# A change to a kernel

A Trainium2 kernel in Tile. Each change is traced through the code before it is run; then its result is given, and at the end why.

## The reference

~~~python
import math
import jax, jax.numpy as jnp
from jax import lax
import numpy as np
D_MODEL = 1024
BATCH = 1
SEQ = 256
DEPTH = 2
N_HEADS = 4
HEAD_DIM = 64
V_DIM = 2 * HEAD_DIM
ATTN_QK = N_HEADS * 2 * HEAD_DIM
ATTN_V = N_HEADS * V_DIM
ROPE_THETA = 10000.0
Q_BLOCK = 128
CONV_CH = 512
CONV_K = 31
CONV_PAD = (CONV_K - 1) // 2
IN_SPLITS = (ATTN_QK, 2 * ATTN_QK, 2 * ATTN_QK + ATTN_V,
             2 * ATTN_QK + ATTN_V + 2 * CONV_CH)
IN_COLS = 2 * ATTN_QK + ATTN_V + 2 * CONV_CH + 2 * D_MODEL
D_FF = 2816
N_EXPERTS = 8
TOP_K = 2
D_EXPERT = 3584
N_DENSE = (DEPTH + 1) // 2
N_MOE = DEPTH // 2
PLE_DIM = 256
EPS = 1e-6
kernel_name = "hybrid_diffattn_conformer_moe_encoder"
def rms_norm(x, g):
    xf = x.astype(jnp.float32)
    y = xf * lax.rsqrt(jnp.mean(xf * xf, axis=-1, keepdims=True) + EPS)
    return (y * g.astype(jnp.float32)).astype(x.dtype)
def layer_norm(x, g, b):
    xf = x.astype(jnp.float32)
    mu = jnp.mean(xf, axis=-1, keepdims=True)
    xc = xf - mu
    y = xc * lax.rsqrt(jnp.mean(xc * xc, axis=-1, keepdims=True) + EPS)
    return (y * g.astype(jnp.float32) + b.astype(jnp.float32)).astype(x.dtype)
def rope_tables(seq, dtype):
    inv_freq = ROPE_THETA ** (-jnp.arange(0, HEAD_DIM, 2, dtype=jnp.float32) / HEAD_DIM)
    ang = jnp.arange(seq, dtype=jnp.float32)[:, None] * inv_freq[None, :]
    return jnp.cos(ang).astype(dtype), jnp.sin(ang).astype(dtype)
def apply_rope(t, cos, sin):
    t1, t2 = jnp.split(t, 2, axis=-1)
    c = cos[:, None, None, :]
    s = sin[:, None, None, :]
    return jnp.concatenate([t1 * c - t2 * s, t2 * c + t1 * s], axis=-1)
def diff_attention(q, k, v, lam):
    b, s = q.shape[0], q.shape[1]
    nb = s // Q_BLOCK
    qb = q.reshape(b, nb, Q_BLOCK, N_HEADS, 2, HEAD_DIM).transpose(1, 0, 2, 3, 4, 5)
    scale = HEAD_DIM ** -0.5
    def one_block(qi):
        sc = jnp.einsum('bqhcd,bkhcd->bhcqk', qi, k).astype(jnp.float32) * scale
        pr = jax.nn.softmax(sc, axis=-1)
        a = pr[:, :, 0] - lam * pr[:, :, 1]
        return jnp.einsum('bhqk,bkhe->bqhe', a.astype(v.dtype), v)
    o = lax.map(one_block, qb)
    return o.transpose(1, 0, 2, 3, 4).reshape(b, s, N_HEADS, V_DIM)
def conformer_conv(u, conv_w, conv_b, ln_g, ln_b, w_out):
    a, g = jnp.split(u, 2, axis=-1)
    z = a * jax.nn.sigmoid(g)
    z = lax.conv_general_dilated(
        z, conv_w[:, None, :], window_strides=(1,), padding=[(CONV_PAD, CONV_PAD)],
        dimension_numbers=('NWC', 'WIO', 'NWC'), feature_group_count=CONV_CH) + conv_b
    z = jax.nn.silu(layer_norm(z, ln_g, ln_b))
    return z @ w_out
def swiglu(h, w_gu, w_down):
    g, u = jnp.split(h @ w_gu, 2, axis=-1)
    return (jax.nn.silu(g) * u) @ w_down
def moe_swiglu(h, w_router, b_router, we_gu, we_down):
    b, s, d = h.shape
    t = h.reshape(b * s, d)
    logits = (t @ w_router).astype(jnp.float32) + b_router.astype(jnp.float32)
    top_v, top_i = lax.top_k(logits, TOP_K)
    top_w = jax.nn.softmax(top_v, axis=-1)
    combine = jnp.sum(jax.nn.one_hot(top_i, N_EXPERTS, dtype=jnp.float32) * top_w[..., None], axis=1)
    combine = combine.astype(h.dtype)
    out = jnp.zeros_like(t)
    for e in range(N_EXPERTS):
        out = out + combine[:, e:e + 1] * swiglu(t, we_gu[e], we_down[e])
    return out.reshape(b, s, d)
def setup_inputs(seed: int = 0) -> dict:
    key = jax.random.key(seed)
    ks = iter(jax.random.split(key, 40))
    def w(shape, fan_in):
        return jax.random.normal(next(ks), shape, jnp.float32) * (fan_in ** -0.5)
    def gain(shape):
        return 1.0 + 0.02 * jax.random.normal(next(ks), shape, jnp.float32)
    def bias(shape, scale=0.02):
        return scale * jax.random.normal(next(ks), shape, jnp.float32)
    return {
        "x": jax.random.normal(next(ks), (BATCH, SEQ, D_MODEL), jnp.float32),
        "p": jax.random.normal(next(ks), (DEPTH, BATCH, SEQ, PLE_DIM), jnp.float32),
        "g_mix": gain((DEPTH, D_MODEL)),
        "w_in": w((DEPTH, D_MODEL, IN_COLS), D_MODEL),
        "lam": 0.1 * jax.random.normal(next(ks), (DEPTH, 4, HEAD_DIM), jnp.float32),
        "g_subln": gain((DEPTH, V_DIM)),
        "w_attn_out": w((DEPTH, ATTN_V, D_MODEL), ATTN_V),
        "conv_w": w((DEPTH, CONV_K, CONV_CH), CONV_K),
        "conv_b": bias((DEPTH, CONV_CH)),
        "conv_ln_g": gain((DEPTH, CONV_CH)),
        "conv_ln_b": bias((DEPTH, CONV_CH)),
        "w_conv_out": w((DEPTH, CONV_CH, D_MODEL), CONV_CH),
        "w_o": w((DEPTH, D_MODEL, D_MODEL), D_MODEL),
        "g_ffn": gain((DEPTH, D_MODEL)),
        "w_ff_gu": w((N_DENSE, D_MODEL, 2 * D_FF), D_MODEL),
        "w_ff_down": w((N_DENSE, D_FF, D_MODEL), D_FF),
        "w_router": w((N_MOE, D_MODEL, N_EXPERTS), D_MODEL),
        "b_router": bias((N_MOE, N_EXPERTS), 0.01),
        "we_gu": w((N_MOE, N_EXPERTS, D_MODEL, 2 * D_EXPERT), D_MODEL),
        "we_down": w((N_MOE, N_EXPERTS, D_EXPERT, D_MODEL), D_EXPERT),
        "g_ple": gain((DEPTH, D_MODEL)),
        "w_ple_gate": w((DEPTH, D_MODEL, D_MODEL), D_MODEL),
        "w_ple_proj": w((DEPTH, PLE_DIM, D_MODEL), PLE_DIM),
        "g_final": gain((D_MODEL,)),
    }
def reference(x, p, g_mix, w_in, lam, g_subln, w_attn_out, conv_w, conv_b, conv_ln_g,
              conv_ln_b, w_conv_out, w_o, g_ffn, w_ff_gu, w_ff_down, w_router, b_router,
              we_gu, we_down, g_ple, w_ple_gate, w_ple_proj, g_final):
    b, s, _ = x.shape
    cos, sin = rope_tables(s, x.dtype)
    for i in range(DEPTH):
        h = rms_norm(x, g_mix[i])
        q, k, v, u, gl = jnp.split(h @ w_in[i], IN_SPLITS, axis=-1)
        q = apply_rope(q.reshape(b, s, N_HEADS, 2, HEAD_DIM), cos, sin)
        k = apply_rope(k.reshape(b, s, N_HEADS, 2, HEAD_DIM), cos, sin)
        v = v.reshape(b, s, N_HEADS, V_DIM)
        lam_init = 0.8 - 0.6 * math.exp(-0.3 * i)
        lf = lam[i].astype(jnp.float32)
        lam_full = (jnp.exp(jnp.sum(lf[0] * lf[1])) - jnp.exp(jnp.sum(lf[2] * lf[3]))
                    + lam_init)
        o = diff_attention(q, k, v, lam_full)
        o = rms_norm(o, g_subln[i]) * (1.0 - lam_init)
        attn_d = o.reshape(b, s, ATTN_V) @ w_attn_out[i]
        conv_d = conformer_conv(u, conv_w[i], conv_b[i], conv_ln_g[i], conv_ln_b[i],
                                w_conv_out[i])
        ga, gc = jnp.split(gl, 2, axis=-1)
        x = x + (jax.nn.sigmoid(ga) * attn_d + jax.nn.sigmoid(gc) * conv_d) @ w_o[i]
        h = rms_norm(x, g_ffn[i])
        if i % 2 == 0:
            x = x + swiglu(h, w_ff_gu[i // 2], w_ff_down[i // 2])
        else:
            m = i // 2
            x = x + moe_swiglu(h, w_router[m], b_router[m], we_gu[m], we_down[m])
        h = rms_norm(x, g_ple[i])
        x = x + jax.nn.sigmoid(h @ w_ple_gate[i]) * (p[i] @ w_ple_proj[i])
    return rms_norm(x, g_final)
_drawn_inputs = setup_inputs
def setup_inputs(seed=0):
    import zlib
    import numpy as np
    out = dict(_drawn_inputs(seed))
    spreads = {}
    factors = {'g_subln': 12.343,
     'conv_ln_g': 5.968,
     'conv_ln_b': 13.487,
     'b_router': 39.6,
     'g_ple': 54.07,
     'g_final': 8.339,
     'g_ffn': 4.422}
    for name, (base, spread) in spreads.items():
        noise = np.random.default_rng([zlib.crc32(name.encode()), seed]).standard_normal(out[name].shape)
        drawn = base * np.exp(spread * noise) if base else spread * noise
        out[name] = __import__('jax').numpy.asarray(drawn.astype(out[name].dtype))
    for name, factor in factors.items():
        out[name] = (out[name] * factor).astype(out[name].dtype)
    return out
~~~

## The kernel

This version passes the check below. Parts that the changes do not touch are left out, as marked.

~~~python
import math
from contextlib import ExitStack
import numpy as np
import concourse.bass as bass
import concourse.tile as tile
from concourse import mybir
from concourse._compat import with_exitstack
F32 = mybir.dt.float32
F32R = mybir.dt.float32r
BF16 = mybir.dt.bfloat16
I32 = mybir.dt.int32
AF = mybir.ActivationFunctionType
ALU = mybir.AluOpType
AX = mybir.AxisListType
P = 128
SEQ = 256
NT = SEQ // P
D = 1024
KD = D // P
NH = 4
DFF = 2816
NE = 8
DE = 3584
PLE = 256
# ... lines 25 to 31 stand in the diff
    def __getitem__(self, idx):
        return Split(self.hi[idx], self.lo[idx])
@with_exitstack
def encoder_kernel(ctx: ExitStack, tc: tile.TileContext, A: dict, out: bass.AP):
    nc = tc.nc
    const = ctx.enter_context(tc.tile_pool(name="const", bufs=1))
    stat = ctx.enter_context(tc.tile_pool(name="stat", bufs=2))
    acts = ctx.enter_context(tc.tile_pool(name="acts", bufs=1))
# ... lines 40 to 45 stand in the diff
    def bank():
        return psum["mm"].tile([P, 512], F32, tag="mm", name="mm")
    def trbank():
        return psum["tr"].tile([P, 512], F32, tag="tr", name="tr") if psum["tr"] else bank()
    x = const.tile([P, NT, D], F32, name="x")
    x_in = A["x"][0].rearrange("(t p) c -> p t c", p=P)
    nc.sync.dma_start(x[:, :, 0:512], x_in[:, :, 0:512])
    ident = const.tile([P, P], F32, name="ident")
    nc.scalar.dma_start(ident, A["c_ident"])
    setup_mem = acts.tile([P, KD * 2 * SEQ], F32, tag="hTa", name="setup")
# ... lines 56 to 87 left out
    iota = const.tile([P, 2, P], F32, name="iota")
# ... lines 89 to 107 left out
        pt = trbank()
# ... lines 109 to 111 left out
        for src, dst in ((vecs, gcols), (cwr[0], cw[0]), (cwr[1], cw[1])):
# ... lines 113 to 133 left out
    def transposes(srcs, pt):
        for i, v in enumerate(srcs):
            nc.tensor.transpose(pt[:, i * P:(i + 1) * P], v, ident)
    class Rows:
        def __init__(self, src, gname, gk0, tag):
            self.src, self.gname, self.gk0 = src, gname, gk0
            self.tag, self.h = tag, None
            self.ss = None
        def T(self, kp):
# ... lines 143 to 148 left out
            if self.gname is None:
                hi, lo = self.h[:, 2 * kp:2 * kp + 2, 0, :], self.h[:, 2 * kp:2 * kp + 2, 1, :]
# ... lines 151 to 153 left out
            for k in range(2):
                kt = 2 * kp + k
                g, hi = col(self.gname, self.gk0 + kt), self.h[:, kt, 0, :]
# ... lines 157 to 163 left out
        def squares(self, half):
# ... lines 165 to 168 left out
            for t in range(NT):
                scr = acts.tile([P, 512], BF16, tag="scr", name="scr")
                nc.scalar.activation(scr, self.src[:, t, half * 512:(half + 1) * 512], AF.Square,
                                     accum_out=self.ss[:, t, half:half + 1])
            if half == 1:
                s = stat.tile([P, NT], F32, tag="ss1", name="ss1")
                nc.vector.tensor_tensor(s, self.ss[:, :, 0], self.ss[:, :, 1], op=ALU.add)
                self.rstd = rsqrt_mean(s, D, NT)
        def lhs(self, k, t):
            ts = slice(t * P, (t + 1) * P)
            return Split(self.h[:, k, 0, ts], self.h[:, k, 1, ts])
    class Weights:
# ... lines 181 to 187 stand in the diff
            for k in range(0, a, self.step):
                src = raw[:, k:k + self.step, :]
                hi = wsp.tile([P, self.step, b], F32R, tag="wH", name="wH")
                nc.scalar.copy(hi, src)
                lo = wsp.tile([P, self.step, b], F32R, tag="wL", name="wL")
                nc.vector.tensor_tensor(lo, src, hi.bitcast(F32), op=ALU.subtract)
                self.parts.append(Split(hi, lo))
        def at(self, k, cols=slice(None)):
            return self.parts[k // self.step][:, k % self.step, cols]
    def passes(a, b):
        return ((a.hi, b.hi), (a.lo, b.hi), (a.hi, b.lo))
    def panel(lhs, w, nk, width=512, hooks={}, ready=(), block=None):
        ps = [bank() for _ in range(NT)]
        k0, ready = 0, list(ready)
# ... lines 202 to 217 left out
        pt = trbank()
# ... lines 219 to 223 left out
        nc.vector.tensor_tensor(d.lo, v, d.hi.bitcast(F32), op=ALU.subtract)
# ... lines 225 to 227 left out
    def mixer(i, nm, nxt, start=None):
        block = 4 if i == 0 else None
        w_in = kview(A["w_in"][i])
        cols = lambda c0, n=512: w_in[:, :, c0:c0 + n]
        with tc.tile_pool(name=f"mix{i}", bufs=1) as mp:
# ... lines 233 to 235 left out
            oT = mp.tile([P, NH, 2, SEQ], F32R, name="oT")
            gate = [mp.tile([P, NT, D], F32, name=f"gate{b}") for b in range(2)]
            acc = mp.tile([P, 4, SEQ], F32, name="acc")
# ... lines 239 to 242 left out
            def gate_panel(b, half, hooks={}):
                sig_gate(b, half, panel(nm.lhs, cols(2560 + b * D + half * 512), KD, hooks=hooks))
            with tc.tile_pool(name=f"att{i}", bufs=1) as ap, tc.tile_pool(name=f"attw{i}", bufs=2) as aw:
# ... lines 246 to 264 left out
                pg = panel(nm.lhs, cols(2048, 256), KD, 256, {0: start} if start else {})
                glu(0, pa, pg)
                pa = panel(nm.lhs, cols(1792, 256), KD, 256)
                pg = panel(nm.lhs, cols(2304, 256), KD, 256, {4: lambda: glu_T(0)})
# ... lines 269 to 326 left out
                def weights_T():
                    for hp in range(2):
                        pt = trbank()
                        transposes([av[2 * hp + h][:, kt * P:(kt + 1) * P] for h in range(2) for kt in range(NT)], pt)
                        aT = aw.tile([P, 2, NT, P], F32, tag="aT", name="aT")
# ... lines 332 to 334 left out
                def values(t):
                    po = bank()
                    for h in range(NH):
                        for kt in range(NT):
                            nc.tensor.matmul(po[:, h * P:(h + 1) * P], av[h, "T"][:, kt, :],
                                             v[:, kt, h * P:(h + 1) * P], start=kt == 0, stop=kt == NT - 1)
                    ss = stat.tile([P, NH], F32, tag="sso", name="sso")
                    for h in range(NH):
                        scr = aw.tile([P, P], F32, tag="scro", name="scro", bufs=1)
                        nc.scalar.activation(scr, po[:, h * P:(h + 1) * P], AF.Square, accum_out=ss[:, h:h + 1])
                    ro = rsqrt_mean(ss, P, NH)
                    o = aw.tile([P, NH, P], F32, tag="o", name="o", bufs=1)
                    for h in range(NH):
                        nc.scalar.activation(o[:, h, :], po[:, h * P:(h + 1) * P], AF.Copy, scale=ro[:, h:h + 1])
                    av["o"] = o
                def values_T(t):
                    pt = trbank()
                    transposes([av["o"][:, h, :] for h in range(NH)], pt)
                    ptv = pt.rearrange("p (a b) -> p a b", a=NH)
                    hi, lo = oT[:, :, 0, t * P:(t + 1) * P], oT[:, :, 1, t * P:(t + 1) * P]
                    nc.scalar.activation(hi, ptv, AF.Copy, scale=gsub[i])
                    nc.vector.scalar_tensor_tensor(lo, ptv, gsub[i], hi.bitcast(F32), op0=ALU.mult, op1=ALU.subtract)
                scores(0)
                gate_panel(0, 0)
                weights_T()
# ... lines 360 to 369 stand in the diff
                        if k == 0:
                            for c in range(2 * half, 2 * half + 2):
                                nc.vector.tensor_scalar(acc[:, c, :], zT[:, c, k:k + SEQ], wk[c],
                                                        col("conv_b", 4 * i + c), op0=ALU.mult, op1=ALU.add)
                        elif k in ACT_TAPS:
                            pr = mp.tile([P, 2, SEQ], F32, tag="tap", name="tap", bufs=2)
                            for c in range(2):
                                nc.scalar.activation(pr[:, c, :], zT[:, 2 * half + c, k:k + SEQ], AF.Copy,
                                                     scale=wk[2 * half + c])
                            nc.vector.tensor_tensor(acc[:, hs, :], acc[:, hs, :], pr, op=ALU.add)
# ... lines 380 to 397 left out
                def conv_T():
                    for pr in range(2):
                        pt = trbank()
                        transposes([zn[t][:, (2 * pr + c) * P:(2 * pr + c + 1) * P] for c in range(2) for t in range(NT)],
                                   pt)
                        for c in range(2):
                            ch = 2 * pr + c
                            nc.scalar.activation(acc[:, ch, :], pt[:, c * SEQ:(c + 1) * SEQ], AF.Silu,
                                                 scale=col("conv_ln_g", 4 * i + ch), bias=col("conv_ln_b", 4 * i + ch))
                        d, src = cT[:, 2 * pr:2 * pr + 2], acc[:, 2 * pr:2 * pr + 2, :]
                        nc.scalar.copy(d[:, :, 0, :], src)
                        nc.vector.tensor_tensor(d[:, :, 1, :], src, d[:, :, 0, :].bitcast(F32), op=ALU.subtract)
                def branch(b, src, wname, half, hooks={}):
                    w = kview(A[wname][i])
                    ps = panel(lambda k, t: Split(src[:, k, 0, t * P:(t + 1) * P], src[:, k, 1, t * P:(t + 1) * P]),
                               w[:, :, half * 512:(half + 1) * 512], 4, hooks=hooks)
                    for t in range(NT):
                        g, g0 = (gate[j][:, t, half * 512:(half + 1) * 512] for j in (b, 0))
                        nc.vector.tensor_tensor(g, ps[t], g, op=ALU.mult)
# ... lines 417 to 426 stand in the diff
                for half in range(2):
                    hooks = {4: lambda: mT.part(1)} if half == 0 else {6: lambda: nxt.part(0)}
                    ps = panel(mT.lhs, w[:, :, half * 512:(half + 1) * 512], KD, hooks=hooks)
                    for t in range(NT):
                        add_x(t, half, ps[t])
    def ffn(nm, nxt):
        with tc.tile_pool(name="ffn", bufs=1) as fp, tc.tile_pool(name="ffnw", bufs=2) as fw:
            w_gu, w_dn = kview(A["w_ff_gu"][0]), kview(A["w_ff_down"][0])
            nf = DFF // P
            aT = Split(fp.tile([P, nf, SEQ], F32R, name="aTH"), fp.tile([P, nf, SEQ], F32R, name="aTL"))
# ... lines 437 to 441 left out
            for c0 in range(0, DFF, 512):
                w = min(512, DFF - c0)
                pg = panel(nm.lhs, w_gu[:, :, c0:c0 + w], KD, w, {2 if c0 == 0 else 4: flush})
# ... lines 445 to 451 left out
            for half in range(2):
                ps = panel(lambda k, t: aT[:, k, t * P:(t + 1) * P], w_dn[:, :, half * 512:(half + 1) * 512], nf,
                           hooks={4: flush} if half == 0 else {nf - 2: lambda: nxt.part(0)})
                for t in range(NT):
                    add_x(t, half, ps[t])
    class Embedding:
        def __init__(self, i, pool):
            self.i, self.pool = i, pool
            self.pr = pool.tile([P, NT, PLE], F32, name="pr")
            nc.scalar.dma_start(self.pr, A["p"][i, 0].rearrange("(t p) c -> p t c", p=P))
# ... lines 462 to 488 left out
    def route(rp, slots, nm, emb, pp):
# ... lines 490 to 503 left out
        for kt in range(KD):
# ... lines 505 to 507 left out
        pt = trbank()
# ... lines 509 to 517 left out
        for j in range(2):
# ... lines 519 to 530 left out
            if j == 0:
                lg2 = rp.tile([P, NT, NE], F32, name="lg2")
                nc.vector.scalar_tensor_tensor(lg2, o, -3.0e38, lg, op0=ALU.mult, op1=ALU.add)
                lg = lg2
        mask = rp.tile([P, NT, NE], BF16, name="mask")
        nc.vector.tensor_tensor(mask, oh[0], oh[1], op=ALU.add)
        pc = trbank()
        nc.tensor.matmul(pc[:, 0:NE], upp, mask[:, 0, :], start=True, stop=True)
        nc.tensor.matmul(pc[:, NE:2 * NE], ones, mask[:, 0, :], start=True, stop=False)
        nc.tensor.matmul(pc[:, NE:2 * NE], upp, mask[:, 1, :], start=False, stop=True)
        nc.tensor.matmul(pc[:, 2 * NE:3 * NE], ones, mask[:, 0, :], start=True, stop=False)
        nc.tensor.matmul(pc[:, 2 * NE:3 * NE], ones, mask[:, 1, :], start=False, stop=True)
        pos = rp.tile([P, NT, NE], F32, name="pos")
# ... lines 544 to 550 stand in the diff
        ht = acts.tile([P, 2, NT, D], F32R, tag="hTa", name="hTa")
        h = Split(ht[:, 0], ht[:, 1])
        with tc.high_priority(offset=500):
            for t in range(NT):
                hf = rp.tile([P, D], F32, name="hf", bufs=2)
                nc.vector.scalar_tensor_tensor(hf, x[:, t, :], rstd[:, t:t + 1], gB, op0=ALU.mult, op1=ALU.mult)
# ... lines 557 to 563 stand in the diff
        nc.scalar.activation(wts[:, 1, :], dif, AF.Exp)
        nc.vector.tensor_scalar(wts[:, 0, :], wts[:, 1, :], 1.0, None, op0=ALU.add)
        nc.vector.reciprocal(wts[:, 0, :], wts[:, 0, :])
        nc.vector.tensor_tensor(wts[:, 1, :], wts[:, 1, :], wts[:, 0, :], op=ALU.mult)
        cmb = rp.tile([P, NT, NE], F32, name="cmb")
        for j in range(2):
            nc.vector.tensor_tensor(oh[j], oh[j], wts[:, j, :].unsqueeze(2).to_broadcast([P, NT, NE]), op=ALU.mult)
        nc.vector.tensor_tensor(cmb, oh[0], oh[1], op=ALU.add)
        key = rp.tile([P, NE], F32, name="key")
        nc.vector.scalar_tensor_tensor(key, pc[:, 2 * NE:3 * NE], float(NE), iota[:, 0, 0:NE],
# ... lines 574 to 577 left out
        order = rp.tile([P, 8], U32, name="order")
        nc.vector.max_index(order, skey, key)
        ids = acts.tile([P, NE], I32, name="ids")
# ... lines 581 to 590 left out
        rcmb = acts.tile([P, NT, NE], F32, name="rcmb")
        rpos = acts.tile([P, NT, NE], F32, name="rpos")
# ... lines 593 to 606 left out
        rest = acts.tile([P, 2, NE], I32, name="rest")
        nc.vector.tensor_scalar(sov, sov, 0.0, None, op0=ALU.max)
        nc.vector.tensor_copy(rest[:, 0, :], sov)
        oidf = acts.tile([P, NE], F32, name="oidf")
        nc.vector.tensor_copy(oidf, oidx)
        osel = rp.tile([P, NE, NE], F32, name="osel")
        nc.vector.tensor_tensor(osel, iota[:, 0:1, 0:NE].to_broadcast([P, NE, NE]),
                                oidf.unsqueeze(2).to_broadcast([P, NE, NE]), op=ALU.is_equal)
        oexp = rp.tile([P, NE], F32, name="oexp")
# ... lines 616 to 626 stand in the diff
    NJ = DE // 512
    def half_up(e, j, b):
        c0 = b * DE + j * 512
        ps = [bank() for _ in e.tiles]
        for k0 in range(0, KD, 4):
            wt = Weights(e.w_gu[:, k0:k0 + 4, c0:c0 + 512])
            for k in range(4):
                for i, tl in enumerate(e.tiles):
                    pairs = tl.pairs(tl.xe[:, k0 + k, :], wt.at(k))
                    for n, (l, r) in enumerate(pairs):
# ... lines 637 to 639 left out
    def narrow_sum(ps, mw):
        up = mw.tile([P, 256], F32, tag="up", name="up")
        nc.scalar.copy(up[0:64, :], ps[64:128, 0:256])
        nc.scalar.copy(up[64:128, :], ps[0:64, 256:512])
        nc.vector.tensor_tensor(up[0:64, :], ps[0:64, 0:256], up[0:64, :], op=ALU.add)
        nc.vector.tensor_tensor(up[64:128, :], ps[64:128, 256:512], up[64:128, :], op=ALU.add)
        return up
    def silu(e, ps, mw):
        out = []
        for tl, p in zip(e.tiles, ps):
            if tl.wide:
                s = mw.tile([P, 512], F32, tag="s", name="s")
# ... lines 652 to 658 stand in the diff
    def times_up(e, ps, sil, mw):
        for tl, p, s in zip(e.tiles, ps, sil):
            nc.vector.tensor_tensor(s, s, p if tl.wide else narrow_sum(p, mw), op=ALU.mult)
    def act_rows(e, acts_, mw):
# ... lines 663 to 677 stand in the diff
            ats.append(aT)
        return ats
    def down(e, j, ats):
        for tl in e.tiles:
            if j == 0 or tl.acc is not None:
                tl.y = [bank(), bank()]
        first = [j == 0 or tl.acc is not None for tl in e.tiles]
        last = [j == NJ - 1 or tl.acc is not None for tl in e.tiles]
        for kk in range(2):
            wt = Weights(e.w_dn[:, 4 * j + 2 * kk:4 * j + 2 * kk + 2, :])
            for k in range(2):
                f = 2 * kk + k
                for i, tl in enumerate(e.tiles):
                    for half in range(2):
                        pairs = tl.pairs(ats[i][:, f, :], wt.at(k, slice(half * 512, (half + 1) * 512)))
                        for n, (l, r) in enumerate(pairs):
                            nc.tensor.matmul(tl.y[half], l, r, start=(first[i] and f == 0 and n == 0),
                                             stop=(last[i] and f == 3 and n == len(pairs) - 1))
        for tl in e.tiles:
            if tl.acc is not None:
                for half in range(2):
                    d = tl.acc[:, half * 512:(half + 1) * 512]
                    if j == 0:
# ... lines 701 to 757 stand in the diff
        return (A["we_gu"][0, bass.ds(e, 1)].rearrange("o (k p) c -> p (o k) c", p=P),
# ... lines 759 to 836 stand in the diff
            with tc.tile_pool(name=f"rest{u}", bufs=1) as mp, tc.tile_pool(name=f"restw{u}", bufs=2) as mw:
                e = nc.values_load(rest[0:1, 1, u:u + 1], engines=[mybir.EngineType.SP], min_val=0, max_val=NE - 1)
                pick = mp.tile([P, NE], F32, name="pick")
                nc.vector.tensor_scalar(pick, iota[:, 0, 0:NE], oidf[:, u:u + 1], None, op0=ALU.is_equal)
                base = mp.tile([P, 1], F32, name="base")
                nc.vector.tensor_tensor(base, pick[:, 1:2], pick[:, 6:7], op=ALU.subtract)
                nc.vector.tensor_tensor(base, base, pick[:, 7:8], op=ALU.subtract)
                nc.vector.tensor_scalar(base, base, 64.0, float(P), op0=ALU.mult, op1=ALU.add)
                sel = mp.tile([P, NT, 2 * P], F32R, name="sel")
                c = []
                for t in range(NT):
                    pc = mp.tile([P, 2], F32, name="pc", bufs=2)
                    for k, src in enumerate((pos, cmb)):
                        w = mp.tile([P, NE], F32, name="w8", bufs=2)
                        nc.vector.tensor_tensor(w, pick, src[:, t, :], op=ALU.mult)
                        nc.vector.tensor_reduce(pc[:, k:k + 1], w, axis=AX.X, op=ALU.add)
                    nc.vector.tensor_tensor(pc[:, 0:1], pc[:, 0:1], base, op=ALU.subtract)
                    nc.vector.tensor_scalar(sel[:, t, :], iota.rearrange("p a b -> p (a b)"), pc[:, 0:1], None,
# ... lines 855 to 865 stand in the diff
                unit(u)
                if u < 2:
                    units(u + 1)
        units(0)
    order = {mybir.EngineType.PE}
    dense = ExitStack()
    open_psum(dense, mm=6, tr=2)
    psum["hTb"] = dense.enter_context(tc.tile_pool(name="hTb", bufs=1))
    with tc.manual_schedule(engines=order):
# ... lines 875 to 879 left out
        with tc.tile_pool(name="ple0", bufs=1) as pool:
# ... lines 881 to 884 left out
            nm = Rows(x, "g_mix", KD, "hTb")
            pp = pool.tile([P, NT, D], F32, name="pp")
            emb.project(pp, 0, 1)
            ple_rows.part(1)
            ple(0, ple_rows, pp, pool, last_hooks={6: lambda: nm.part(0)})
        moe_rows = Rows(x, "g_ffn", KD, "hTb")
        mixer(1, nm, moe_rows)
# ... lines 892 to 898 stand in the diff
        banks = ExitStack()
        open_psum(banks, mm=8)
        psum["tr"] = None
        moe_main(r, slots)
        experts.close()
    ahead = ExitStack()
    ap = ahead.enter_context(tc.tile_pool(name="ahead", bufs=1, side="right"))
    w_gate, ready = kview(A["w_ple_gate"][1])[:, :, 0:512], []
    for k in range(0, KD, 4):
        ready.append(ap.tile([P, 4, 512], F32, name=f"ahead{k}"))
# ... lines 909 to 932 left out
        ple(1, nm, pp, lp, ready=ready, cuts=(0, 512, 768, D), finished=finished)
# ... lines 934 to 971 left out
~~~

## The check

Each version is built for the chip and then run in the instruction-level simulator with its race detector on. The run must end, and the outputs must be finite and agree with the reference within bounds. A version can fail by a data race, a semaphore race, a deadlock, NaN or inf, wrong values, a read of memory that it has not written, or a refusal by the build. The simulator fills memory that was never written with NaN and refuses most reads of bytes that still belong to an earlier tile. Tile gives a tile its slot at its first write; tiles of one tag take their slots in the order in which the code first writes them, while other ready work may be reordered; a deadlock over slots is found when the kernel is built. The race detector takes semaphore waits and drains, with what follows from them, as order. Queue order serves between TensorE's matmuls and transposes, except in the row-tile case below; on another engine it does not order a compute instruction's write after an earlier compute instruction's read, whatever the distance. It also counts as data races, when nothing orders them, two engines on one PSUM bank and 32-partition quadrant, reads included; two matmuls from different row tiles of one tiling mode into one bank and quadrant; and two Pool instructions in which different Q7 cores both read or both write the same 16 partitions, the cores being counted from each operand's start partition. A wait on an engine's compute instruction covers its earlier compute instructions. Most reads of SBUF or PSUM bytes last written under another tensor's name are refused, padding included.

## Change 1, to the kernel above

~~~diff
--- before.py
+++ after.py
@@ -25,7 +25,7 @@
 CK = 31
 CPAD = 15
 EPS = 1e-6
-ACT_TAPS = range(2, CK, 5)
+ACT_TAPS = range(2, CK, 6)
 class Split:
     def __init__(self, hi, lo):
         self.hi, self.lo = hi, lo
@@ -40,6 +40,7 @@
     wraw = ctx.enter_context(tc.tile_pool(name="wraw", bufs=4))
     wsp = ctx.enter_context(tc.tile_pool(name="wsp", bufs=6))
     psum = {}
+    more_raw = [wraw]
     def open_psum(stack, **bufs):
         for tag, n in bufs.items():
             psum[tag] = stack.enter_context(tc.tile_pool(name=tag, bufs=n, space=bass.MemoryType.PSUM))
@@ -181,7 +182,8 @@
         def __init__(self, ap, raw=None):
             a, b = ap.shape[1], ap.shape[2]
             if raw is None:
-                raw = wraw.tile([P, a, b], F32, tag="raw", name="raw")
+                more_raw.append(more_raw.pop(0))
+                raw = more_raw[-1].tile([P, a, b], F32, tag="raw", name="raw")
                 nc.sync.dma_start(raw, ap)
             self.step = max(1, a // 2)
             self.parts = []
@@ -360,10 +362,9 @@
                 scores(1)
                 gate_panel(0, 1, {4: lambda: values(0)})
                 weights_T()
-                gate_panel(1, 0, {2: lambda: values_T(0), 4: lambda: values(1)})
-                gate_panel(1, 1, {4: lambda: values_T(1)})
+                gate_panel(1, 0, {2: lambda: values_T(0), 3: lambda: values(1), 7: lambda: values_T(1)})
             with tc.tile_pool(name=f"cnv{i}", bufs=1) as cp:
-                for half in range(2):
+                def conv(half):
                     hs = slice(2 * half, 2 * half + 2)
                     for k in range(CK):
                         wk = [cw[i][:, k * 4 + c:k * 4 + c + 1] for c in range(4)]
@@ -417,10 +418,12 @@
                         if b == 1:
                             nc.vector.tensor_tensor(g0, g, g0, op=ALU.add)
                 mT = Rows(gate[0], None, 0, "hTa")
+                conv(0)
+                conv(1)
                 branch(0, oT, "w_attn_out", 0)
+                branch(0, oT, "w_attn_out", 1)
                 conv_norm()
-                branch(0, oT, "w_attn_out", 1)
-                conv_T()
+                gate_panel(1, 1, {5: conv_T})
                 branch(1, cT, "w_conv_out", 0)
                 branch(1, cT, "w_conv_out", 1, {3: lambda: mT.part(0)})
                 w = kview(A["w_o"][i])
@@ -544,7 +547,7 @@
         nc.vector.scalar_tensor_tensor(pos.rearrange("p t e -> p (t e)"), pc[:, 0:2 * NE], 1.0,
                                        mask.rearrange("p t e -> p (t e)"), op0=ALU.add, op1=ALU.mult)
         nc.vector.tensor_scalar(pos, pos, -1.0, None, op0=ALU.add)
-        sel0 = slots.tile([P, NT, 2 * P], F32R, tag="sel0", name="sel0", bufs=1)
+        sel0 = rp.tile([P, NT, 2 * P], F32R, name="sel0")
         for t in range(NT):
             nc.vector.tensor_scalar(sel0[:, t, :], iota.rearrange("p a b -> p (a b)"), pos[:, t, 0:1], None,
                                     op0=ALU.is_equal)
@@ -557,7 +560,7 @@
                 nc.scalar.copy(h.hi[:, t, :], hf)
                 nc.vector.tensor_tensor(h.lo[:, t, :], hf, h.hi[:, t, :].bitcast(F32), op=ALU.subtract)
         first = slots.tile([P, KD, 2, P], F32R, tag="xt", name="xt")
-        gather(h, lambda t: sel0[:, t, :], lambda kt, v: nc.scalar.copy(first[:, kt], v[:, :, 0:P]))
+        run(gather(h, sel0, lambda kt, v: nc.scalar.copy(first[:, kt], v[:, :, 0:P])))
         dif = rp.tile([P, NT], F32, name="dif")
         nc.vector.tensor_tensor(dif, top[1][:, :, 0], top[0][:, :, 0], op=ALU.subtract)
         wts = rp.tile([P, 2, NT], F32, name="wts")
@@ -616,11 +619,11 @@
         nc.vector.tensor_tensor(osel, osel, ordf.unsqueeze(1).to_broadcast([P, NE, NE]), op=ALU.mult)
         nc.vector.tensor_reduce(oexp, osel, axis=AX.X, op=ALU.add)
         nc.vector.tensor_copy(rest[:, 1, :], oexp)
-        return dict(h=h, sel0=sel0, first=first, cmb=rcmb, pos=rpos, ids=ids, rest=rest, oidf=oidf)
+        return dict(h=h, first=first, cmb=rcmb, pos=rpos, ids=ids, rest=rest, oidf=oidf)
     class Tile_:
-        def __init__(self, xe, selT, cmb, acc=None):
+        def __init__(self, xe, pick, cmb, acc=None):
             self.wide = isinstance(xe, Split)
-            self.xe, self.selT, self.cmb, self.acc = xe, selT, cmb, acc
+            self.xe, self.pick, self.cmb, self.acc = xe, pick, cmb, acc
             self.y = None
         def pairs(self, a, w):
             return passes(a, w) if self.wide else ((a, w.hi), (a, w.lo))
@@ -652,7 +655,7 @@
                 nc.scalar.activation(s, p, AF.Silu)
             else:
                 up = narrow_sum(p, mw)
-                s = mw.tile([P, 256], F32, tag="ns", name="ns")
+                s = mw.tile([P, 256], F32, tag="ns", name="ns", bufs=4)
                 nc.scalar.activation(s, up, AF.Silu)
             out.append(s)
         return out
@@ -663,15 +666,14 @@
         ats = []
         for tl, s in zip(e.tiles, acts_):
             if tl.wide:
-                aT = Split(mw.tile([P, 4, P], F32R, tag="aTH", name="aTH"),
-                           mw.tile([P, 4, P], F32R, tag="aTL", name="aTL"))
+                aT = Split(*[mw.tile([P, 4, P], F32R, tag=f"aT{q}", name=f"aT{q}", bufs=3) for q in "HL"])
                 act_T(aT, 0, s, 0, 512)
             else:
                 pt = trbank()
                 for f in range(2):
                     nc.tensor.transpose(pt[:, f * P:(f + 1) * P], s[:, f * P:(f + 1) * P], ident)
                 v = pt[:, :2 * P].rearrange("p (f h c) -> p f h c", f=2, h=2)
-                aT = mw.tile([P, 4, P], F32R, tag="aTn", name="aTn")
+                aT = mw.tile([P, 4, P], F32R, tag="aTn", name="aTn", bufs=3)
                 av = aT.rearrange("p (h f) c -> p f h c", h=2)
                 nc.scalar.copy(av[:, :, :, 0:64], v)
                 nc.vector.tensor_tensor(av[:, :, :, 64:128], v, av[:, :, :, 0:64].bitcast(F32), op=ALU.subtract)
@@ -701,57 +703,82 @@
                         nc.scalar.copy(d, tl.y[half])
                     else:
                         nc.vector.tensor_tensor(d, tl.y[half], d, op=ALU.add)
-    def scatter(tl, mw):
-        selT = tl.selT()
-        for half in range(2):
-            y = tl.y[half] if tl.acc is None else tl.acc[:, half * 512:(half + 1) * 512]
-            ys = Split(mw.tile([P, 512], F32R, tag="yH", name="yH"), mw.tile([P, 512], F32R, tag="yL", name="yL"))
-            nc.scalar.copy(ys.hi, y)
-            nc.vector.tensor_tensor(ys.lo, y, ys.hi.bitcast(F32), op=ALU.subtract)
-            for t in range(NT):
-                po = bank()
-                for j, r in enumerate((ys.hi, ys.lo)):
-                    nc.tensor.matmul(po, selT[:, t * P:(t + 1) * P], r, start=j == 0, stop=j == 1)
-                v = x[:, t, half * 512:(half + 1) * 512]
-                nc.vector.scalar_tensor_tensor(v, po, tl.cmb[t], v, op0=ALU.mult, op1=ALU.add)
+    class Scatter:
+        def __init__(self, tl, mw):
+            self.cmb, self.ys = tl.cmb, []
+            for half in range(2):
+                y = tl.y[half] if tl.acc is None else tl.acc[:, half * 512:(half + 1) * 512]
+                ys = Split(*[mw.tile([P, 4, P], F32R, tag=f"aT{q}", name=f"y{q}", bufs=3).rearrange("p a b -> p (a b)")
+                             for q in "HL"])
+                nc.scalar.copy(ys.hi, y)
+                nc.vector.tensor_tensor(ys.lo, y, ys.hi.bitcast(F32), op=ALU.subtract)
+                self.ys.append(ys)
+            cols = mw.tile([P, NT, P], F32, tag="cols", name="cols", bufs=1)
+            tl.pick(cols)
+            pt = trbank()
+            transposes([cols[:, t, :] for t in range(NT)], pt)
+            self.selT = mw.tile([P, SEQ], F32R, tag="selT", name="selT", bufs=1)
+            nc.vector.tensor_copy(self.selT, pt[:, :SEQ])
+        def add(self):
+            for half, ys in enumerate(self.ys):
+                for t in range(NT):
+                    po = bank()
+                    for j, r in enumerate((ys.hi, ys.lo)):
+                        nc.tensor.matmul(po, self.selT[:, t * P:(t + 1) * P], r, start=j == 0, stop=j == 1)
+                    v = x[:, t, half * 512:(half + 1) * 512]
+                    nc.vector.scalar_tensor_tensor(v, po, self.cmb[t], v, op0=ALU.mult, op1=ALU.add)
     class Expert:
         def __init__(self, weights, tiles):
             self.w_gu, self.w_dn = weights
             self.tiles = tiles
-    def run_chunks(chunks, mw, hooks={}):
-        prev = None
-        def finish(ats):
-            e, j = prev[:2]
-            down(e, j, ats)
-            if j == NJ - 1:
-                for tl in e.tiles:
-                    scatter(tl, mw)
+    def run(steps):
+        for _ in steps:
+            pass
+    def lane(chunks, mw, extra={}):
+        prev, todo, ready, along = None, [], None, iter(())
+        def spare():
+            nonlocal ready
+            if ready:
+                ready.add()
+            ready = Scatter(todo.pop(0), mw) if todo else None
+            next(along, None)
         for n, (e, j) in enumerate(chunks):
+            if j == 0:
+                run(along)
+                e = e()
+            elif prev:
+                e = prev[0]
             sil = silu(e, half_up(e, j, 0), mw)
             if prev:
                 ats = act_rows(prev[0], prev[2], mw)
+            spare()
+            yield
             times_up(e, half_up(e, j, 1), sil, mw)
+            spare()
+            yield
             if prev:
-                finish(ats)
+                down(*prev[:2], ats)
+                if prev[1] == NJ - 1:
+                    todo += prev[0].tiles
+            spare()
             prev = (e, j, sil)
-            if n in hooks:
-                hooks[n]()
-        finish(act_rows(prev[0], prev[2], mw))
+            if n in extra:
+                along = extra[n]()
+            yield
+        down(*prev[:2], act_rows(prev[0], prev[2], mw))
+        todo += prev[0].tiles
+        while todo or ready:
+            spare()
+            yield
     def gather(h, sel, dst):
         for kt in range(KD):
             pg = bank()
             for s, src in enumerate((h.hi, h.lo)):
                 for t in range(NT):
-                    nc.tensor.matmul(pg[:, s * 256:(s + 1) * 256], src[:, t, kt * P:(kt + 1) * P], sel(t),
+                    nc.tensor.matmul(pg[:, s * 256:(s + 1) * 256], src[:, t, kt * P:(kt + 1) * P], sel[:, t, :],
                                      start=t == 0, stop=t == NT - 1)
             dst(kt, pg.rearrange("p (s c) -> p s c", s=2))
-    def transposed_sel(cols, pool):
-        pt = trbank()
-        for t in range(NT):
-            nc.tensor.transpose(pt[:, t * P:(t + 1) * P], cols(t), ident)
-        selT = pool.tile([P, SEQ], F32R, tag="selT", name="selT", bufs=1)
-        nc.vector.tensor_copy(selT, pt[:, :SEQ])
-        return selT
+            yield
     def expert_weights(e):
         if isinstance(e, int):
             return kview(A["we_gu"][0, e]), kview(A["we_down"][0, e])
@@ -759,78 +786,73 @@
                 A["we_down"][0, bass.ds(e, 1)].rearrange("o (k p) c -> p (o k) c", p=P))
     def moe_main(r, slots):
         h, cmb, pos = r["h"], r["cmb"], r["pos"]
-        with tc.tile_pool(name="moe", bufs=1) as mp, tc.tile_pool(name="moew", bufs=2) as mw:
-            iota2 = iota.rearrange("p a b -> p (a b)")
-            def pick(dst, ramp, t, i):
-                nc.vector.tensor_scalar(dst, ramp, pos[:, t, i:i + 1], None, op0=ALU.is_equal)
+        ramp = iota.rearrange("p a b -> p (a b)")
+        with tc.tile_pool(name="raw2", bufs=2) as raw2, tc.tile_pool(name="moe", bufs=1) as mp, tc.tile_pool(name="moew", bufs=2) as mw:
+            def pick(dst, first, t, i):
+                n = dst.shape[1]
+                nc.vector.tensor_scalar(dst, ramp[:, first:first + n], pos[:, t, i:i + 1], None, op0=ALU.is_equal)
             def weights_of(i):
                 if i == 0:
                     return expert_weights(0)
                 return expert_weights(nc.values_load(r["ids"][0:1, i:i + 1], engines=[mybir.EngineType.SP],
                                                      min_val=0, max_val=NE - 1))
-            def rows_of(n, sel2):
-                xts = [slots.tile([P, KD, 2, P], F32R, tag="xt", name="xt") for m in range(n)]
+            def wide(xt, i):
+                def cols(dst):
+                    for t in range(NT):
+                        pick(dst[:, t, :], 0, t, i)
+                return Tile_(Split(xt[:, :, 0, :], xt[:, :, 1, :]), cols, [cmb[:, t, i:i + 1] for t in range(NT)])
+            def narrow(xn, first, i, acc=None):
+                def cols(dst):
+                    for t in range(NT):
+                        for k in range(2):
+                            pick(dst[:, t, k * 64:(k + 1) * 64], first, t, i)
+                return Tile_(xn.rearrange("p k s c -> p k (s c)"), cols, [cmb[:, t, i:i + 1] for t in range(NT)], acc)
+            more_raw[:] = [wraw] * 4 + [raw2] * 2
+            tiles = {0: [wide(r["first"], 0)]}
+            def wide_rows(*ranks):
+                sel = mw.tile([P, NT, 2 * P], F32R, tag="sel", name="sel", bufs=1)
+                for t in range(NT):
+                    for m in range(2):
+                        pick(sel[:, t, m * P:(m + 1) * P], 0, t, ranks[m % len(ranks)])
+                xts = [slots.tile([P, KD, 2, P], F32R, tag="xt", name="xt") for i in ranks]
+                yield
                 def dst(kt, v):
-                    for m in range(n):
-                        nc.scalar.copy(xts[m][:, kt], v[:, :, m * P:(m + 1) * P])
-                gather(h, sel2, dst)
-                return xts
-            def wide(xt, i, cols):
-                return Tile_(Split(xt[:, :, 0, :], xt[:, :, 1, :]),
-                             lambda: transposed_sel(lambda t: cols(t).bitcast(F32), mw),
-                             [cmb[:, t, i:i + 1] for t in range(NT)])
-            sel0 = r["sel0"]
-            e0 = Expert(weights_of(0), [wide(r["first"], 0, lambda t: sel0[:, t, 0:P])])
-            sel = mp.tile([P, NT, 6, P], F32R, name="sel")
-            seln = mp.tile([P, NT, 4, 64], F32R, name="seln")
-            ex = {0: e0}
-            def wide_pair(i):
-                xts = rows_of(min(2, 6 - i), lambda t: sel[:, t, i - 1:i + 1, :].rearrange("p a b -> p (a b)"))
-                return [wide(xt, i + m, lambda t, m=m: sel[:, t, i - 1 + m, :]) for m, xt in enumerate(xts)]
-            def after_start():
-                for t in range(NT):
-                    for i in range(1, 6):
-                        pick(sel[:, t, i - 1, :], iota[:, 0, :], t, i)
-                    pick(sel[:, t, 5, :], iota[:, 1, :], t, 5)
-                    pick(seln[:, t, 0, :], iota[:, 1, 0:64], t, 1)
-                    pick(seln[:, t, 1, :], iota[:, 0, 0:64], t, 6)
-                    pick(seln[:, t, 2, :], iota[:, 0, 0:64], t, 7)
-                    pick(seln[:, t, 3, :], iota[:, 1, 64:128], t, 1)
-                first = wide_pair(1)
+                    for m, xt in enumerate(xts):
+                        nc.scalar.copy(xt[:, kt], v[:, :, m * P:(m + 1) * P])
+                yield from gather(h, sel, dst)
+                for i, xt in zip(ranks, xts):
+                    tiles[i] = [wide(xt, i)]
+            def narrow_rows(*slots64):
+                sel = mw.tile([P, NT, 2 * P], F32R, tag="sel", name="sel", bufs=1)
+                for t in range(NT):
+                    for m in range(4):
+                        i, first = slots64[m % 3]
+                        pick(sel[:, t, m * 64:(m + 1) * 64], first, t, i)
                 xn = mp.tile([P, KD, 3, 2, 64], F32R, tag="xn", name="xn")
-                gather(h, lambda t: seln[:, t].rearrange("p a b -> p (a b)"),
-                       lambda kt, v: nc.scalar.copy(xn[:, kt].rearrange("p m s c -> p s m c"),
-                                                    v[:, :, 0:192].rearrange("p s (m c) -> p s m c", m=3)))
-                def narrow(m, i, acc):
-                    def twice(t):
-                        return seln[:, t, m:m + 1, :].to_broadcast([P, 2, 64]).rearrange("p a b -> p (a b)")
-                    def selT():
-                        d = mw.tile([P, NT, 2, 64], F32, tag="dup", name="dup", bufs=1)
-                        nc.vector.tensor_copy(d, seln[:, :, m:m + 1, :].to_broadcast([P, NT, 2, 64]).bitcast(F32))
-                        return transposed_sel(lambda t: d[:, t].rearrange("p a b -> p (a b)"), mw)
-                    return Tile_(xn[:, :, m].rearrange("p k s c -> p k (s c)"), selT,
-                                 [cmb[:, t, i:i + 1] for t in range(NT)], acc)
-                ex[1] = Expert(weights_of(1), [first[0], narrow(0, 1, mp.tile([P, D], F32, name="acc"))])
-                ex[6] = Expert(weights_of(6), [narrow(1, 6, None)])
-                ex[7] = Expert(weights_of(7), [narrow(2, 7, None)])
-                ex[2] = Expert(weights_of(2), [first[1]])
-            def second_pair():
-                for i, tl in zip((3, 4), wide_pair(3)):
-                    ex[i] = Expert(weights_of(i), [tl])
-            def third():
-                ex[5] = Expert(weights_of(5), wide_pair(5))
-            order = [(0, j) for j in range(NJ)]
-            small = [(6, j) for j in range(NJ)] + [(7, j) for j in range(NJ)]
-            for j in range(NJ):
-                order += [(1, j)] + small[2 * j:2 * j + 2]
-            for i in range(2, 6):
-                order += [(i, j) for j in range(NJ)]
-            hooks = {1: after_start, NJ + 2: second_pair, 5 * NJ + 2: third}
-            class Chunks:
-                def __iter__(self):
-                    for i, j in order:
-                        yield ex[i], j
-            run_chunks(Chunks(), mw, hooks)
+                yield
+                yield from gather(h, sel, lambda kt, v: nc.scalar.copy(
+                    xn[:, kt].rearrange("p m s c -> p s m c"), v[:, :, 0:192].rearrange("p s (m c) -> p s m c", m=3)))
+                for m, (i, first) in enumerate(slots64):
+                    acc = mp.tile([P, D], F32, name="acc") if i == 1 else None
+                    tiles.setdefault(i, []).append(narrow(xn[:, :, m], first, i, acc))
+            def start():
+                yield from wide_rows(1, 2)
+                yield from narrow_rows((1, P), (6, 0), (7, 0))
+            def chunks(*ranks):
+                return [((lambda i=i: Expert(weights_of(i), tiles[i])), j) for i in ranks for j in range(NJ)]
+            main = lane(chunks(0, 1, 2, 3, 4, 5), mw, {0: start, 2 * NJ + 2: lambda: wide_rows(3, 4),
+                                                       3 * NJ + 1: lambda: wide_rows(5)})
+            small = lane(chunks(6, 7), mw)
+            for _ in range(3 * NJ):
+                next(main)
+            busy, n = True, 0
+            while busy:
+                next(main)
+                n += 1
+                for _ in range(1 if n % 3 else 2):
+                    busy = next(small, small) is not small
+            run(main)
+            more_raw[:] = [wraw]
     def moe_rest(r):
         h, cmb, pos, rest, oidf = r["h"], r["cmb"], r["pos"], r["rest"], r["oidf"]
         def unit(u):
@@ -855,11 +877,11 @@
                                             op0=ALU.is_equal)
                     c.append(pc[:, 1:2])
                 xt = mp.tile([P, KD, 2, P], F32R, name="xt")
-                gather(h, lambda t: sel[:, t, :], lambda kt, v: nc.scalar.copy(xt[:, kt], v[:, :, 0:P]))
-                tl = Tile_(Split(xt[:, :, 0, :], xt[:, :, 1, :]),
-                           lambda: transposed_sel(lambda t: sel[:, t, 0:P].bitcast(F32), mw), c)
-                ex = Expert(expert_weights(e), [tl])
-                run_chunks([(ex, j) for j in range(NJ)], mw)
+                run(gather(h, sel, lambda kt, v: nc.scalar.copy(xt[:, kt], v[:, :, 0:P])))
+                def cols(dst):
+                    nc.vector.tensor_copy(dst, sel[:, :, 0:P].bitcast(F32))
+                ex = Expert(expert_weights(e), [Tile_(Split(xt[:, :, 0, :], xt[:, :, 1, :]), cols, c)])
+                run(lane([(lambda: ex, j) for j in range(NJ)], mw))
         def units(u):
             n = nc.values_load(rest[0:1, 0, u:u + 1], min_val=0, max_val=SEQ * NE)
             with tc.If(n > 0):
@@ -892,7 +914,7 @@
         pp1 = ctx.enter_context(tc.tile_pool(name="pp1", bufs=1, side="right"))
         pp = pp1.tile([P, NT, D], F32, name="pp")
         experts = ExitStack()
-        slots = experts.enter_context(tc.tile_pool(name="slots", bufs=4, side="right"))
+        slots = experts.enter_context(tc.tile_pool(name="slots", bufs=3, side="right"))
         with tc.tile_pool(name="route", bufs=1) as rp:
             r = route(rp, slots, moe_rows, Embedding(1, rp), pp)
         dense.close()
~~~

### Trace

1. The diff, hunk by hunk.
 - `ACT_TAPS` step 5 becomes 6.
 - `more_raw` list; `Weights` rotates it and takes `raw` from the last pool.
 - Mixer: values hooks become 2, 3, 7; `gate_panel(1, 1)` moves after `conv_norm` with hook 5; the conv loop becomes `conv(half)`.
 - `sel0` goes from `slots` to `rp`; the gather runs through `run`; `Tile_` takes `pick`.
 - `ns` gets 4 buffers; `aTH`, `aTL`, `aTn` get 3.
 - `scatter` becomes class `Scatter` with `add`, whose ys share tags `aTH`/`aTL`; `cols` and `selT` have 1 buffer.
 - `run_chunks` becomes generator `lane`; `gather` yields.
 - `moe_main` interleaves two lanes; `raw2` is a new pool; `moe_rest` is adapted; `slots` has 3 buffers.

2. Taps. The range is now 2, 8, 14, 20, 26. k=0 stays in its own branch, and tap 7, for instance, falls to the remaining branch, whose lines are left out but which already served taps such as 1 and 3. Each tap is still added once.

3. Mixer order. `av["o"]` is one dict entry: `values_T(0)` at hook 2 reads it before `values(1)` at hook 3 rebinds it, and `values_T(1)` at 7 reads the new one. All are inside the att pools. Tile `o` has 1 buffer; its second write waits for transposes issued earlier on PE. Hooks 5 and 7 lie within KD=8; the panel's loop is left out, though hook 3 is used with nk=4.

4. Does something read `gate[1]` half 1, or `cT`, too early? `gate_panel(1, 1, {5: conv_T})` stands before both `branch(1, …)` calls, and `conv_T` after `conv_norm`, which follows `conv(0)`, `conv(1)`. `nm.lhs` is read there later than before, but the `hTb` rewrite comes from `nxt.part(0)`, hooked in the second `w_o` panel, later still. Closed.

5. Python of `lane`. At j=0 `run(along)` then `e = e()`; at j>0 `e = prev[0]`, an Expert. `along` is rebound in the generator and read through the closure cell; `ready` is nonlocal. `run` and `gather` are bound before `route` is called.

6. Is `tiles[i]` set when used? `start` is attached at the end of chunk 0. It has 1+8 yields for the wide rows and 1+8 for the narrow, 18 in all; chunks 1 to 6 give 18 spares, leaving its last statements. `for _ in range(3 * NJ)` stops at chunk 6 part 3, so `tiles[6]` is not there yet. The loop, however, calls `next(main)` first: step 22 is chunk 7 part 1, where `run(along)` finishes it. Only then does the small lane call `tiles[6]`. `tiles[1]` is the wide tile, then the narrow appended. Ranks 3, 4 attach at chunk 16 and are drained by chunk 21; rank 5 attaches at 22, needed at 35.

7. `xt` slots, 3. `first` takes one, ranks 1 and 2 the others. Rank 3's reuses rank 0's, last read in chunk 6; rank 4's reuses rank 1's, last read in chunk 13; the gather starts in chunk 17. Rank 5's, from chunk 23, reuses rank 2's, last read in chunk 20. Every wait is on earlier PE work.

8. `aTH` slots, 3, with PE in program order. One lane: chunk 14 part 3 runs `down`, freeing aT, then Scatter takes 2. Chunk 15 part 1 takes aT (3 live), then `add` reads two, and the narrow tile's Scatter takes two again (3). Part 2 adds. No fourth is needed.

9. Can both lanes hold ys at once? Per 3 main steps there are 4 small steps. Small Scatter for rank 6 is small step 24 (chunk 7 part 3). That is n=18, after main step 39, chunk 12 part 3, whose `down` freed aT. At n=19 main chunk 13 part 1 takes one aT: 3 live. Then small step 25 adds. The tail: n=33 gives small steps 43 (Scatter) and 44 (add), after main chunk 17 part 3. Main Scatters fall at n=3 and n=24, 25, with adds at n=4 and n=25, 26. They do not overlap, so `selT` and `cols` with one buffer also suffice.

10. Other tags. `s` (2): previous and current, the previous freed by `act_rows` in the same step. `ns` (4): up to two per lane. `aTn` (3): one per lane between part 1 and part 3.

11. PSUM, 8 banks of `mm`. Persistent y: 2 for main, 2 for small. Expert 1's narrow y adds 2 during `down`: 6. `half_up` for expert 1 gives 4+2, and transposes or gathers one each, drained by ACT and VectorE whose targets wait only on earlier work. Expert 0's y is evacuated by Scatter at chunk 7 part 3, before `down(1, 0)` at chunk 8. No cycle.

12. Space in bytes per partition during `moe_main`. `slots`: 4·8192+2048 becomes 3·8192, −10240. `moe`: `sel` 6144 and `seln` 2048 gone, −8192. `moew`: before, up 2048, s 4096, ns 2048, aTH/aTL/aTn 12288, yH/yL 8192, selT 1024, dup 1024 = 30720. After, up 2048, s 4096, ns 4096, aT tags 18432, cols 1024, selT 1024, sel 2048 = 32768, +2048. `raw2`: 2·8192, +16384. The sum is 0, so the former fit holds. In `route`, +2048 for `sel0` against −10240. In the rest units, ys leave (−8192), aT grow +4096, cols +1024.

13. Values. `narrow` writes cols twice over 64 columns, as `dup` did; `(1, P)` selects ramp 128..191, as `iota[:, 1, 0:64]` did. Rank 0 now picks from `rpos[:, t, 0:1]` rather than `pos[:, t, 0:1]`. The `rpos` fill is left out, but `rcmb` column 0 already served expert 0 with weights `expert_weights(0)`, so rank 0 is expert 0.

14. Legality and names. `cols` is F32 with F32 `ident`; `selT` is F32R from a VectorE copy out of PSUM, with one PSUM input, which the Trainium skill's PSUM page allows. Names `yH` and `aTH` share bytes, but ys is written over all 512 columns before `add` reads. The new writers are ACT and VectorE; no Pool instruction touches PSUM. `more_raw` is restored to `[wraw]` before `raw2` closes, and each pool sees its tag in code order.

15. Weighing: the riskiest access is the ys pair in 3 shared `aTH` slots across two lanes; the schedule `1 if n % 3 else 2` keeps the Scatters apart. The residue is the unseen `rpos` fill and the hook loop. The forecast is a pass.

Verdict before the run: it passes the check (chance of passing: 81 in 100).

### Result

The version passed the check.

## Why change 1 passed

A near version gave wrong values:

~~~text
output 0 (1, 256, 1024): relative error 9.108e-01 (under 2e-2 is asked for); farthest at (0, 111, 973): -25.15167808532715 for 22.86672019958496
~~~

From that version to this one:

~~~diff
--- before.py
+++ after.py
@@ -363,5 +363,5 @@
                 gate_panel(0, 1, {4: lambda: values(0)})
                 weights_T()
-                gate_panel(1, 0, {2: lambda: values(1), 4: lambda: values_T(0), 7: lambda: values_T(1)})
+                gate_panel(1, 0, {2: lambda: values_T(0), 3: lambda: values(1), 7: lambda: values_T(1)})
             with tc.tile_pool(name=f"cnv{i}", bufs=1) as cp:
                 def conv(half):
~~~

The order most easily broken here is that of the two query blocks through the single dictionary entry `av["o"]`. `values(t)` ends with `av["o"] = o`, and `values_T(t)` transposes `av["o"]` into the columns of `oT` that belong to its own `t`. The line that keeps them paired is `{2: lambda: values_T(0), 3: lambda: values(1), 7: lambda: values_T(1)}`: block 0 is transposed before the entry is rebound.

The near version had `2: lambda: values(1), 4: lambda: values_T(0)`. The name is looked up when the hook runs, so `values_T(0)` finds block 1's tile. Columns 0 to 127 of `oT` then hold block 1's attention output, as do columns 128 to 255. Tile orders accesses to whichever tile is named, so the one buffer of `o` gives no race. Block 0's tile has no transpose left that must precede its reuse, so there is no deadlock either. The data is finite and wrong.

That fits the message: relative error 9.108e-01, with the farthest element at row 111, inside block 0. The element itself is not traced by the message, and the next layer's attention can spread the error further.

The deciding rule comes from the code: the entry is rebound as the kernel is traced. The same order would be wrong on a chip (not run).

The trace in hindsight. The forecast was right. Step 3 decided it: it names the rebinding of `av["o"]` and the order of hooks 2, 3 and 7, the very order that the near version lacks. Recounted: 18 yields of `start` against spares in chunks 1 to 6, small step 24 at n=18, steps 43 and 44 at n=33, and the space changes −10240 − 8192 + 2048 + 16384 = 0. Step 15 ranked the shared `aTH` slots as the riskiest access; step 9 had closed those.

Left-out lines carried step 2 (the remaining tap branch), step 3 (the hook loop) and step 13 (the `rpos` fill). The pass settles these for the simulator.

To carry over. When hooks that pass a tile through one rebound name or dictionary entry are reordered, list the rebinds and reads in trace order and check that each consumer runs before the next producer rebinds it; the tile dependencies follow the object that was bound, not the one that was meant.
